# A change to a kernel

A Trainium2 kernel in Tile. Each change is traced through the code before it is run; then its result is given, and at the end why.

## The inputs

From the reference program:

~~~python
D_MODEL = 1024
BATCH = 1
SEQ = 256
DEPTH = 2
CHUNK = 64
D_MIX = D_MODEL
POOL_WINDOWS = (2, 4, 8, 16)
N_POOL_GROUPS = len(POOL_WINDOWS)
D_POOL = D_MIX // 4
POOL_GC = D_POOL // N_POOL_GROUPS
D_SGU = D_MIX // 2
SGU_HEADS = 4
SGU_HD = D_SGU // SGU_HEADS
SGU_BLOCK = 128
D_CONV = D_MIX - D_POOL - D_SGU
CONV_W = 3
D_IN = D_POOL + 2 * D_SGU + 3 * D_CONV
SPLITS = (D_POOL, D_POOL + D_SGU, D_POOL + 2 * D_SGU, D_POOL + 2 * D_SGU + D_CONV, D_POOL + 2 * D_SGU + 2 * D_CONV)
D_FF = (7 * D_MODEL) // 2
N_EXPERTS = 8
TOP_K = 2
N_DENSE = (DEPTH + 1) // 2
N_MOE = DEPTH // 2
EPS = 1e-6
kernel_name = "hybrid_pool_sgu_shortconv_moe"
_drawn_inputs = setup_inputs
def setup_inputs(seed: int = 0) -> dict:
    key = jax.random.key(seed)
    ks = jax.random.split(key, 24)
    def nrm(k, shape, scale):
        return jax.random.normal(k, shape, jnp.float32) * scale
    return {
        "x": nrm(ks[0], (BATCH, SEQ, D_MODEL), 1.0),
        "norm1_g": 1.0 + nrm(ks[1], (DEPTH, D_MODEL), 0.05),
        "w_in": nrm(ks[2], (DEPTH, D_MODEL, D_IN), D_MODEL ** -0.5),
        "pool_w": nrm(ks[3], (DEPTH, N_POOL_GROUPS, POOL_GC, POOL_GC), POOL_GC ** -0.5),
        "pool_scale": 1.0 + nrm(ks[4], (DEPTH, D_POOL), 0.1),
        "sgu_ln_g": 1.0 + nrm(ks[5], (DEPTH, D_SGU), 0.05),
        "sgu_ln_b": nrm(ks[6], (DEPTH, D_SGU), 0.02),
        "sgu_w": nrm(ks[7], (DEPTH, SGU_HEADS, SGU_BLOCK, SGU_BLOCK), SGU_BLOCK ** -0.5),
        "sgu_b": 1.0 + nrm(ks[8], (DEPTH, SGU_HEADS, SGU_BLOCK), 0.05),
        "conv_w": nrm(ks[9], (DEPTH, CONV_W, D_CONV), CONV_W ** -0.5),
        "group_g": 1.0 + nrm(ks[10], (DEPTH, D_MIX), 0.05),
        "w_out": nrm(ks[11], (DEPTH, D_MIX, D_MODEL), D_MIX ** -0.5),
        "norm2_g": 1.0 + nrm(ks[12], (DEPTH, D_MODEL), 0.05),
        "ffn_w_gate": nrm(ks[13], (N_DENSE, D_MODEL, D_FF), D_MODEL ** -0.5),
        "ffn_w_up": nrm(ks[14], (N_DENSE, D_MODEL, D_FF), D_MODEL ** -0.5),
        "ffn_w_down": nrm(ks[15], (N_DENSE, D_FF, D_MODEL), D_FF ** -0.5),
        "router_w": nrm(ks[16], (N_MOE, D_MODEL, N_EXPERTS), D_MODEL ** -0.5),
        "router_b": nrm(ks[17], (N_MOE, N_EXPERTS), 0.01),
        "moe_w_gate": nrm(ks[18], (N_MOE, N_EXPERTS, D_MODEL, D_FF), D_MODEL ** -0.5),
        "moe_w_up": nrm(ks[19], (N_MOE, N_EXPERTS, D_MODEL, D_FF), D_MODEL ** -0.5),
        "moe_w_down": nrm(ks[20], (N_MOE, N_EXPERTS, D_FF, D_MODEL), D_FF ** -0.5),
        "final_g": 1.0 + nrm(ks[21], (D_MODEL,), 0.05),
    }
def setup_inputs(seed=0):
    import zlib
    import numpy as np
    out = dict(_drawn_inputs(seed))
    spreads = {}
    factors = {'sgu_ln_b': 3.386, 'router_b': 4.577}
    for name, (base, spread) in spreads.items():
        noise = np.random.default_rng([zlib.crc32(name.encode()), seed]).standard_normal(out[name].shape)
        drawn = base * np.exp(spread * noise) if base else spread * noise
        out[name] = __import__('jax').numpy.asarray(drawn.astype(out[name].dtype))
    for name, factor in factors.items():
        out[name] = (out[name] * factor).astype(out[name].dtype)
    return out
~~~

## The kernel

This version passes the check below. Parts that the changes do not touch are left out, as marked.

~~~python
from contextlib import ExitStack
import concourse.bass as bass
import concourse.tile as tile
from concourse import mybir
from concourse._compat import with_exitstack
F32 = mybir.dt.float32
F32R = mybir.dt.float32r
BF16 = mybir.dt.bfloat16
I32 = mybir.dt.int32
AF = mybir.ActivationFunctionType
ALU = mybir.AluOpType
AX = mybir.AxisListType
PSUM = bass.MemoryType.PSUM
P = 128
D = 1024
T = 256
NB = T // P
KD = D // P
FF = 3584
NPAN = FF // 512
NE = 8
EPS = 1e-6
PAD = 16
OFF = 1000.0
NEG = -3.0e38
C_PS, C_CW, C_GA, C_GC, C_SB, C_RW = 0, 4, 16, 20, 24, 32
# ... lines 27 to 33 stand in the diff
                 w_in, w_out, w_gate, w_up, w_down, m_gate, m_up, m_down, out):
    nc = tc.nc
    NRAW, NWC, NWH = 7, 5, 8
    cst = ctx.enter_context(tc.tile_pool(name="cst", bufs=1))
    wp = ctx.enter_context(tc.tile_pool(name="wp", bufs=2))
    sb = ctx.enter_context(tc.tile_pool(name="sb", bufs=2))
    mxs = ExitStack()
    mx = mxs.enter_context(tc.tile_pool(name="mx", bufs=1))
    ps = ctx.enter_context(tc.tile_pool(name="ps", bufs=4, space=PSUM))
    def bank(tag, name):
        return ps.tile([P, 512], F32, tag=tag, name=name)
# ... lines 45 to 48 left out
    def panel_steps(n_exp):
        steps = []
        if n_exp == 1:
            flat = [(0, n) for n in range(NPAN)]
        else:
            flat = [(2 * p + j, n) for p in range(n_exp // 2) for n in range(NPAN) for j in range(2)]
        for i, (e, n) in enumerate(flat):
            last = i == len(flat) - 1
            steps.append(("G", e, n))
            if n_exp == 1 and not last and i > 0:
                steps.append(("D",) + flat[i - 1])
            steps.append(("U", e, n))
# ... lines 61 to 65 left out
    def add_ffn(steps, g, u, d):
        for kind, e, n in steps:
            src = {"G": g, "U": u, "D": d}[kind]
# ... lines 69 to 73 left out
    moe0 = 2 * len(order)
    add_ffn(moe_steps, m_gate, m_up, m_down)
    NW = len(order)
    extra = []
    HALF = (0, 2 * NW - 1)
    raws, conv, pos, slots = {}, {}, [0, 0, 0], {}
# ... lines 80 to 87 left out
    def w_dma(j, between=None):
        while pos[0] < min(j, NW):
            i = pos[0]
            tag, bufs = raw_tag(i)
# ... lines 92 to 98 left out
            for j2 in range(parts):
                q = slice(j2 * 2048 // parts, (j2 + 1) * 2048 // parts)
                nc.sync.dma_start(t[:, q], order[i][:, q])
                if between and j2 == 0:
# ... lines 103 to 105 left out
    def w_conv(j, eng=None):
        while pos[1] < min(j, 2 * NW):
            i = pos[1]
            w_dma(i // 2 + 1)
            r = raws[i // 2][:, (i % 2) * 1024:(i % 2 + 1) * 1024]
            h = wp.tile([P, 1024], F32R, tag="wh", name=f"wh{i}", bufs=NWH)
            lo = wp.tile([P, 1024], F32R, tag="wl", name=f"wl{i}", bufs=NWC)
            for q in [slice(0, 512), slice(512, 1024)] if i in HALF else [slice(0, 1024)]:
                nc.scalar.copy(h[:, q], r[:, q])
            e = eng or nc.vector
            cut = 704 if i >= 2 * NW - 4 else 1024
            e.tensor_tensor(lo[:, :cut], r[:, :cut], h[:, :cut].bitcast(F32), op=ALU.subtract)
            if cut < 1024:
                nc.gpsimd.tensor_tensor(lo[:, cut:], r[:, cut:], h[:, cut:].bitcast(F32), op=ALU.subtract)
            conv[i] = (h, lo)
            pos[1] += 1
            if i % 2:
                del raws[i // 2], r
    def piece(k, hold=False):
        i = pos[2]
        pos[2] += 1
        w_dma(NW)
# ... lines 128 to 134 stand in the diff
        first = pos[2]
        w_conv(first + NWC)
        return [piece(k, True) for _ in range(n)]
    def release(chain, n=NWC):
        with ExitStack() as st:
            for ins in chain:
                st.enter_context(tc.issue_after(ins.ins))
            w_conv(min(pos[2] + NWC, pos[1] + n))
    def mm3(o, xh, xl, wh, wl, start, stop):
        nc.tensor.matmul(o, xh, wh, start=start, stop=False)
        nc.tensor.matmul(o, xl, wh, start=False, stop=False)
        nc.tensor.matmul(o, xh, wl, start=False, stop=stop)
    xs = cst.tile([P, NB, D], F32, name="xs")
    con = cst.tile([P, N_CON], F32, name="con")
    par = cst.tile([P, C_WS], F32, name="par")
    rcnt = mx.tile([P, 2, T], F32, name="rcnt")
    wsT = mx.tile([P, 2, 4, P], F32, name="wsT")
    nc.sync.dma_start(xs[:, 0, :512], x[:P, :512])
    nc.scalar.dma_start(con[:, :P], consts[:, :P])
    nc.scalar.dma_start(par, params[:, :C_WS])
    w_dma(1, lambda: nc.sync.dma_start(xs[:, 0, 512:], x[:P, 512:]))
    nc.sync.dma_start(xs[:, 1], x[P:])
# ... lines 157 to 159 left out
    nc.sync.dma_start(con[:, P:], consts[:, P:K_RC])
    nc.sync.dma_start(rcnt, consts[:, K_RC:].rearrange("p (c t) -> p c t", c=2))
    def load_rows(l, eng):
        lnr = mx.tile([P, D], F32, tag="lnr", name=f"lnr{l}")
        eng.dma_start(lnr, rows[l].partition_broadcast(P))
        gbr = mx.tile([P, 512], F32, tag="gbr", name=f"gbr{l}")
        eng.dma_start(gbr, rows_s[l].partition_broadcast(P))
        return lnr, gbr
# ... lines 168 to 174 stand in the diff
    mhalf = cst.tile([P, 2], F32, name="mhalf")
    nc.vector.memset(mhalf, -0.5)
    nc.scalar.copy(mhalf[:, 1:2], mhalf[:, 0:1])
    ones_b = cst.tile([P, P], BF16, name="ones_b")
    nc.vector.memset(ones_b, 1.0)
    tri_b = cst.tile([P, P], BF16, name="tri_b")
    rwg = cst.tile([P, KD, NE], F32, name="rwg")
    def load_rest():
        nc.vector.tensor_copy(tri_b, con[:, K_TRI:K_TRI + P])
        nc.gpsimd.memset(wsT[64:, :, :, :64], 0.0)
        nc.vector.tensor_tensor(scg, par[:, C_PS:C_PS + 4], par[:, C_GA:C_GA + 4], op=ALU.mult)
        nc.vector.tensor_tensor(rwg, par[:, C_RW:C_RW + 64].rearrange("p (k e) -> p k e", k=KD),
                                par[:, C_N2 + 8:C_N2 + 16].unsqueeze(2).to_broadcast([P, KD, NE]), op=ALU.mult)
# ... lines 188 to 193 left out
    rb_t = cst.tile([P, NE], F32, name="rb_t")
    nc.gpsimd.dma_start(rb_t, rb.partition_broadcast(P))
    scg = cst.tile([P, 4], F32, name="scg")
    apad = mx.tile([P, 2, PAD + T], F32, name="apad")
    nc.gpsimd.memset(apad[:, :, :PAD], 0.0)
    s_t = mx.tile([P, 2, PAD + T], F32, name="s_t")
    nc.gpsimd.memset(s_t[:, :, :PAD], 0.0)
    t_t = mx.tile([P, 2, PAD + T], F32, name="t_t")
    nc.gpsimd.memset(t_t[:, :, :PAD], 0.0)
# ... lines 203 to 209 stand in the diff
        return (r, i) if ins else r
    last_junk = []
    def stats(b, nm, ins=False):
        junk = t2(f"junk{nm}{b}", BF16)
        last_junk[:] = [junk]
        ss = [col(f"ss{nm}{b}{i}") for i in range(2)]
        for i in range(2):
            q = slice(i * 512, (i + 1) * 512)
            nc.scalar.activation(junk, xs[:, b, q], AF.Square, scale=1.0 / 32.0, accum_out=ss[i])
        tot = col(f"tot{nm}{b}")
        nc.vector.scalar_tensor_tensor(tot, ss[0], EPS, ss[1], op0=ALU.add, op1=ALU.add)
        if ins:
            return (tot, *rstd_of(tot, f"rs{nm}{b}", True))
        return tot, rstd_of(tot, f"rs{nm}{b}")
    def transpose4(src, i, nm, tag="mm"):
        pt = bank(tag, f"tr{nm}")
        for c in range(4):
            nc.tensor.transpose(pt[:, c * P:(c + 1) * P], src[:, (i * 4 + c) * P:(i * 4 + c + 1) * P], ident)
        return pt
    def split(hi, lo, pt):
        return (nc.scalar.copy(hi, pt),
                nc.vector.tensor_tensor(lo, pt, hi.bitcast(F32), op=ALU.subtract))
    def big(name, dt=F32R):
        return sb.tile([P, KD, T], dt, tag="big", name=name, bufs=4)
    def scaled_T(b, nm, c0, hT, lT):
        pts = [transpose4(xs[:, b], i, f"{nm}{b}{i}").rearrange("p (c t) -> p c t", c=4) for i in range(2)]
# ... lines 236 to 245 left out
    def token_products(acc, hT, lT, groups, between=None):
        k0 = 0
        for gi, n in enumerate(groups):
            ws = group(2, n) if n > 1 else [piece(2)]
            for b in range(NB):
                tk = slice(b * P, (b + 1) * P)
                for j in range(2 * n):
                    kk = k0 + j
                    wh, wl = ws[j // 2]
# ... lines 255 to 258 left out
    def channel_products(acc, hT, lT):
        for c in range(2):
            wh, wl = piece(8)
# ... lines 262 to 277 left out
    def mixer(l, hT, lT, tots, rss, after):
        def token_panel(nm, tag):
            acc = [bank(tag, f"{nm}{l}{b}") for b in range(NB)]
            token_products(acc, hT, lT, (3, 1) if nm == "v" else (1, 1, 1, 1))
            return acc
        def channel_panel(nm, tag="mm"):
# ... lines 284 to 307 left out
        us = []
# ... lines 309 to 369 left out
        py = bank("dn", f"py{l}").rearrange("p (c t) -> p c t", c=2)
# ... lines 371 to 400 left out
        def project(acc, b, k, w, first, last):
            wh, wl = w
# ... lines 403 to 425 left out
        if l == 1:
            mxs.close()
            extra[:] = [ctx.enter_context(tc.tile_pool(name="wx", bufs=1)), pos[0]]
# ... lines 429 to 444 left out
    def dense_ffn(hT, lT, rss, after):
        gact, hTs, acc = {}, {}, {}
# ... lines 447 to 449 left out
        for kind, e, n in dense_steps:
            last = n == NPAN - 1
            if kind == "G" and n == 0:
                pp = [bank("mm", f"G0{b}") for b in range(NB)]
                token_products(pp, hT, lT, (3, 1))
                gs = []
                for b in range(NB):
                    gt = t2(f"sg0{b}")
# ... lines 458 to 460 left out
            elif kind == "G":
                for i in range(2):
                    pp = channel_products(bank("mm", f"G{n}{i}"), hT, lT)
                    gt = t2(f"sg{n}{i}")
# ... lines 465 to 467 left out
            elif kind == "U":
                for i in range(2):
                    pp = channel_products(bank("mm", f"U{n}{i}"), hT, lT)
                    if n == 0:
# ... lines 472 to 476 left out
                        gt = t2(f"sgT{i}")
                        nc.vector.tensor_tensor(v(gt), v(pt), rB, op=ALU.mult)
                    else:
                        gt = gact.pop((n, i))
                        nc.gpsimd.tensor_tensor(v(gt), v(gt), rB, op=ALU.mult)
                    nc.vector.tensor_tensor(gt, gt, pp, op=ALU.mult)
                    hh, hl = t2(f"hh{n}{i}", F32R), t2(f"hl{n}{i}", F32R)
                    split(hh, hl, gt)
                    hTs[n, i] = (v(hh), v(hl))
            else:
                if n == 0:
                    for b in range(NB):
                        for i in range(2):
                            acc[b, i] = bank("dn", f"dn{b}{i}")
                k0 = 0
                for g in (1, 3) if last else (1, 1, 1, 1):
                    ws = group(1, g) if g > 1 else [piece(1)]
                    for b in range(NB):
                        tk = slice(b * P, (b + 1) * P)
                        for j, (wh, wl) in enumerate(ws):
                            hh, hl = hTs[n, (k0 + j) // 2]
                            c = (k0 + j) % 2
                            for i in range(2):
                                q = slice(i * 512, (i + 1) * 512)
                                mm3(acc[b, i], hh[:, c, tk], hl[:, c, tk], wh[:, 0, q], wl[:, 0, q],
                                    n == 0 and k0 + j == 0, last and k0 + j == 3)
                        if last and k0 > 0:
                            with tc.high_priority():
                                for i in range(2):
                                    q = slice(i * 512, (i + 1) * 512)
                                    nc.vector.tensor_tensor(xs[:, b, q], acc[b, i], xs[:, b, q], op=ALU.add)
                            release(after(b))
                    k0 += g
    posm = cst.tile([P, NB, NE, 2], F32, name="posm")
# ... lines 511 to 517 stand in the diff
    rank = cst.tile([P, NB, NE], F32, name="rank")
    selb = cst.tile([P, NB, NE], BF16, name="selb")
    rsx = cst.tile([P, NB, 2], F32R, name="rsx")
    last_pow = []
    def route_block(b, xh, xl):
        pts = [transpose4(xs[:, b], i, f"r{b}{i}") for i in range(2)]
        xT = []
        for i in range(2):
            t = t2(f"rT{b}{i}")
            if i == 0:
                nc.scalar.copy(t, pts[i])
            else:
                nc.vector.tensor_copy(t, pts[i])
            xT.append(t.rearrange("p (c t) -> p c t", c=4))
        _, rs, pw = stats(b, "r", True)
        plt = bank("mm", f"plt{b}")
        for k in range(KD):
            nc.tensor.matmul(plt[:NE, :P], rwg[:, k], xT[k // 4][:, k % 4], start=k == 0, stop=k == KD - 1)
        lt = sb.tile([NE, P], F32, tag="lt", name=f"lt{b}")
        nc.vector.tensor_copy(lt, plt[:NE, :P])
        plb = bank("mm", f"plb{b}")
        nc.tensor.transpose(plb[:, :NE], lt, ident[:NE, :NE])
        nc.vector.scalar_tensor_tensor(lg[:, b], plb[:, :NE], rs, rb_t, op0=ALU.mult, op1=ALU.add)
        li = lg[:, b].unsqueeze(1).to_broadcast([P, NE, NE])
        lj = lg[:, b].unsqueeze(2).to_broadcast([P, NE, NE])
        gt = sb.tile([P, NE, NE], F32, tag="r64", name=f"r_gt{b}", bufs=2)
        eq = sb.tile([P, NE, NE], F32, tag="r64", name=f"r_eq{b}", bufs=2)
        nc.vector.tensor_tensor(gt, li, lj, op=ALU.is_gt)
        nc.vector.tensor_tensor(eq, li, lj, op=ALU.is_equal)
        nc.vector.tensor_tensor(eq, eq, tri8, op=ALU.mult)
        nc.vector.tensor_tensor(gt, gt, eq, op=ALU.add)
# ... lines 549 to 559 left out
        for _ in range(n):
            nc.tensor.matmul(pw, ones_b, last_junk[0], start=True, stop=True)
    def route_slots():
        pr = bank("mm", "prank")
# ... lines 564 to 574 left out
    def route_rest(pr):
        def s8(name):
            return cst.tile([P, NB, NE], F32, name=name)
        def s1(name):
            return cst.tile([P, NB, 1], F32, name=name)
        tmp, hot = s8("r_tmp"), [s8("r_o0"), s8("r_o1")]
        mx = [s1("r_m0"), s1("r_m1")]
        for r in range(2):
            nc.vector.tensor_scalar(hot[r], rank, float(r), None, op0=ALU.is_equal)
            nc.vector.tensor_tensor(tmp, hot[r], lg, op=ALU.mult)
            nc.vector.tensor_reduce(mx[r], tmp, axis=AX.X, op=ALU.add)
        ex, den, p1, p2 = s1("r_ex"), s1("r_den"), s1("r_p1"), s1("r_p2")
        nc.vector.tensor_tensor(ex, mx[1], mx[0], op=ALU.subtract)
        nc.scalar.activation(ex, ex, AF.Exp)
        nc.vector.tensor_scalar(den, ex, 1.0, None, op0=ALU.add)
        nc.vector.reciprocal(p1, den)
        nc.vector.tensor_tensor(p2, ex, p1, op=ALU.mult)
        comb = s8("r_comb")
        nc.vector.tensor_tensor(comb, hot[0], p1.to_broadcast([P, NB, NE]), op=ALU.mult)
        nc.vector.tensor_tensor(tmp, hot[1], p2.to_broadcast([P, NB, NE]), op=ALU.mult)
        nc.vector.tensor_tensor(comb, comb, tmp, op=ALU.add)
        nc.vector.tensor_copy(combx[:, :, :, 0], comb)
        nc.vector.tensor_tensor(combx[:, :, :, 1], comb, combx[:, :, :, 0].bitcast(F32), op=ALU.subtract)
        cm = cst.tile([P, 1], F32, name="r_cm")
        nc.vector.tensor_reduce(cm, pr[:, 16:24], axis=AX.X, op=ALU.max)
        nc.vector.tensor_copy(cmax, cm)
    def one_hot(p, nm):
        S = sb.tile([P, NB, 2, P], F32R, tag="S", name=f"S{nm}{p}", bufs=1)
        io = iotam.rearrange("p (h t) -> p h t", h=2).unsqueeze(1).to_broadcast([P, 2, 2, 64])
        for b in range(NB):
            nc.vector.tensor_tensor(S[:, b].rearrange("p j (h t) -> p j h t", h=2), io,
                                    posm[:, b, 2 * p:2 * p + 2].unsqueeze(3).to_broadcast([P, 2, 2, 64]),
                                    op=ALU.is_equal)
        return S
    def one_hot_T(S, e, nm):
        return slot_rest(slot_products(S, e, nm), e, nm)
    def slot_products(S, e, nm):
        j = e % 2
        pst = bank("mm", f"pst{nm}")
        for b in range(NB):
            nc.tensor.transpose(pst[:, b * P:(b + 1) * P], S[:, b, j].bitcast(F32), ident)
        for b in range(NB):
            nc.tensor.matmul(pst[:, T:T + 2], S[:, b, j], rsx[:, b], start=b == 0, stop=b == 1)
        for b in range(NB):
            nc.tensor.matmul(pst[:, T + 2:T + 4], S[:, b, j], combx[:, b, e], start=b == 0, stop=b == 1)
        return pst
    def slot_rest(pst, e, nm):
        ST = sb.tile([P, NB, P], F32R, tag="ST", name=f"ST{nm}", bufs=4)
        nc.scalar.copy(ST, pst[:, :T].rearrange("p (b t) -> p b t", b=NB))
        pv = pst[:, T:T + 4].rearrange("p (s h) -> p s h", h=2)
        rh = sb.tile([P, 2], F32, tag="rh", name=f"rh{nm}", bufs=2)
# ... lines 626 to 636 stand in the diff
        gather_low(px, i, X)
    def gather_products(S, xh, xl, i, nm, tag):
        px = bank(tag, f"px{nm}{i}").rearrange("p (c j t) -> p c j t", c=2, j=2)
        for c in range(2):
            q = slice((i * 2 + c) * P, (i * 2 + c + 1) * P)
            for b in range(NB):
                r = S[:, b].rearrange("p j t -> p (j t)")
                o = px[:, c].rearrange("p j t -> p (j t)")
                nc.tensor.matmul(o, xh[:, b, q], r, start=b == 0, stop=False)
                nc.tensor.matmul(o, xl[:, b, q], r, start=False, stop=b == 1)
        return px
# ... lines 648 to 670 stand in the diff
        nc.vector.scalar_tensor_tensor(yl, acc, rs[:, 1:2], yh.bitcast(F32), op0=ALU.mult, op1=ALU.subtract)
        return yh, yl
    def scatter(ys, i, nm):
        q = slice(i * 512, (i + 1) * 512)
        for b in range(NB):
            po = bank("mm", f"po{nm}{b}{i}")
            for m, (ST, y) in enumerate(ys):
                nc.tensor.matmul(po, ST[:, b], y[0], start=m == 0, stop=False)
                nc.tensor.matmul(po, ST[:, b], y[1], start=False, stop=m == len(ys) - 1)
# ... lines 680 to 687 stand in the diff
            before.setdefault(n, []).extend(todo)
        def pe_on(n, *todo):
            behind.setdefault(n, []).extend(todo)
        def next_piece(k):
            now[0] += 1
            for f in before.pop(now[0], []):
                f()
            return piece(k)
# ... lines 696 to 729 stand in the diff
            X[p] = x_tiles(p, "e")
        def third(e, todo):
            with tc.If(cnt[e] > 64):
                for o, a, w in todo:
                    mm(o, a, w, start=False, stop=False)
        def splits(m, i, s):
            y = {}
            def high():
                y["h"] = t2(f"yhe{m}{i}", F32R)
                nc.scalar.activation(y["h"], acc[m][i], AF.Copy, scale=rs[m][:, 1:2])
            def low():
                y["l"] = t2(f"yle{m}{i}", F32R)
                nc.vector.scalar_tensor_tensor(y["l"], acc[m][i], rs[m][:, 1:2], y["h"].bitcast(F32),
                                               op0=ALU.mult, op1=ALU.subtract)
            on(s, high)
            on(s + 1, low)
            return y
        def scatters(ys, i, s, nm):
            q = slice(i * 512, (i + 1) * 512)
            for b in range(NB):
                o = {}
                def products(b=b, o=o):
                    o["p"] = bank("mm", f"po{nm}{b}{i}")
                    for k, (m, y) in enumerate(ys):
                        mm(o["p"], ST[m][:, b], y["h"], start=k == 0, stop=False)
                        mm(o["p"], ST[m][:, b], y["l"], start=False, stop=k == len(ys) - 1)
                def add(b=b, o=o):
                    nc.vector.tensor_tensor(xs[:, b, q], o.pop("p"), xs[:, b, q], op=ALU.add)
                pe_on(s + b, products)
                on(s + b + 2, add)
        def chunk(p, i, s):
            o = {}
            def products():
                o["p"] = gather_products(Sp[p], xh, xl, i, f"e{p}", "mm")
            pe_on(s, products)
            on(s + 1, lambda: gather_high(o["p"], i, X[p]))
            on(s + 2, lambda: gather_low(o.pop("p"), i, X[p]))
        def slots(p, s):
            for j in range(2):
                e, o = 2 * p + j, {}
# ... lines 770 to 776 stand in the diff
            begin(0)
            for i in range(4):
                gather(Sp[0], xh, xl, i, X[0], "e0", "dn")
            nc.vector.tensor_scalar(heavy, light, -1.0, 1.0, op0=ALU.mult, op1=ALU.add)
            nc.vector.tensor_copy(cnti, pr[:, 16:24])
# ... lines 782 to 790 stand in the diff
            p, j = e // 2, e % 2
            pp = bank("mm", f"{kind}e{e}{n}")
            todo = []
# ... lines 794 to 860 stand in the diff
                    elif 2 <= n < 6:
                        chunk(p + 1, n - 2, s + D0 + 1)
                    elif n == 6:
                        for m in range(2):
                            on(s + G0 + 2 + 2 * m, lambda e=e, p=p, m=m: fold_high(X[p + 1], e + 1 + m))
                            on(s + G0 + 3 + 2 * m, lambda e=e, p=p, m=m: fold_low(X[p + 1], e + 1 + m))
                        slots(p + 1, s + D0)
                if j == 1 and n == 0 and p > 0:
                    for i in range(2):
                        ys = [(m, splits(m, i, s + (U0 + 1 if i else G0 + 1))) for m in (e - 3, e - 2)]
                        scatters(ys, i, s + (D0 if i else U0), f"e{e}")
                if e == NE - 1 and n == 5:
                    fin = extra[0].tile([P, D], F32, tag="rx", name="fin", bufs=1)
                    nc.scalar.dma_start(fin, rows[2].partition_broadcast(P))
                    fin_row[:] = [fin[:, :512], fin[:, 512:]]
# ... lines 876 to 887 stand in the diff
    def finish(nm):
        q = [slice(i * 512, (i + 1) * 512) for i in range(2)]
        xg = []
        for b in range(NB):
            t = t2(f"xf{nm}{b}")
            nc.gpsimd.tensor_tensor(t, xs[:, b, q[0]], fin_row[0], op=ALU.mult)
            xg.append(t)
        junk = [t2(f"fj{nm}{i}", BF16) for i in range(2)]
        ss = [[col(f"fs{nm}{b}{i}") for i in range(2)] for b in range(NB)]
        for i in range(2):
            for b in range(NB):
                nc.scalar.activation(junk[i], xs[:, b, q[i]], AF.Square, scale=1.0 / 32.0, accum_out=ss[b][i])
        rs = []
        for b in range(NB):
            tot = col(f"ft{nm}{b}")
            nc.vector.scalar_tensor_tensor(tot, ss[b][0], EPS, ss[b][1], op0=ALU.add, op1=ALU.add)
            rs.append(rstd_of(tot, f"fr{nm}{b}"))
        for b in range(NB):
            o = [t2(f"o{nm}{b}{i}") for i in range(2)]
            nc.scalar.activation(o[0], xg[b], AF.Copy, scale=rs[b])
            nc.vector.scalar_tensor_tensor(o[1], xs[:, b, q[1]], rs[b], fin_row[1], op0=ALU.mult, op1=ALU.mult)
            for i in range(2):
                (nc.scalar if i else nc.sync).dma_start(out[b * P:(b + 1) * P, q[i]], o[i])
    def overflow(xh, xl):
        cm = nc.values_load(cmax[0:1, 0:1], min_val=0, max_val=T)
        with tc.If(cm > P):
            nc.vector.tensor_scalar(posm, posm, -float(P), None, op0=ALU.add)
            for e in range(NE):
                if e % 2 == 0:
                    S = one_hot(e // 2, "v")
# ... lines 918 to 924 stand in the diff
                    nc.sync.dma_start(r, src)
                    res = []
                    for i in range(2):
                        h = wp.tile([P, 1024], F32R, tag="wh", name="vwh", bufs=NWH)
                        lo = wp.tile([P, 1024], F32R, tag="wl", name="vwl", bufs=NWC)
                        split(h, lo, r[:, i * 1024:(i + 1) * 1024])
                        res.append((h.rearrange("p (k n) -> p k n", k=k), lo.rearrange("p (k n) -> p k n", k=k)))
                    return res
                for n in range(NPAN):
                    pp = []
                    for wsrc in (m_gate, m_up):
                        pq = bank("mm", f"vp{e}{n}")
                        pp.append(pq)
                        for kh in range(2):
                            ws = conv3(wsrc[(e * NPAN + n) * 2 + kh], 2)
# ... lines 940 to 946 stand in the diff
                    pt = transpose4(ht, 0, f"v{e}{n}").rearrange("p (c t) -> p c t", c=4)
                    hh = t2(f"vhh{e}{n}", F32R).rearrange("p (c t) -> p c t", c=4)
                    hl = t2(f"vhl{e}{n}", F32R).rearrange("p (c t) -> p c t", c=4)
                    split(hh, hl, pt)
                    for kb in range(2):
                        halves = e == NE - 1 and n == NPAN - 1
                        ws = conv3(m_down[(e * NPAN + n) * 2 + kb], 2 if halves else 1)
                        for j in range(4):
                            kk, i = (j, kb) if halves else (kb * 2 + j // 2, j % 2)
                            h, lo = (t[:, j % 2] if halves else t[:, 0, i * 512:(i + 1) * 512] for t in ws[j // 2])
                            mm3(acc[i], hh[:, kk], hl[:, kk], h, lo, n == 0 and kk == 0, n == NPAN - 1 and kk == 3)
                for i in range(2):
                    scatter([(ST, y_split(acc[i], rs, i, f"v{e}"))], i, f"v{e}")
            finish("v")
    def entry(nm, c0):
        hT, lT = big(f"hT{nm}"), big(f"lT{nm}")
# ... lines 963 to 971 left out
    hT, lT, st, after = entry("a", C_N1)
# ... lines 973 to 979 left out
    hT, lT, st, _ = nxt
    nxt = entry("c", C_N1 + 8)
    dense_ffn(hT, lT, of(st, 1), nxt[3])
    hT, lT, st, _ = nxt
    xh = sb.tile([P, NB, D], F32R, tag="big", name="xh", bufs=4)
    xl = sb.tile([P, NB, D], F32R, tag="big", name="xl", bufs=4)
# ... lines 986 to 990 left out
    with tc.high_priority():
        pr = route_slots()
# ... lines 993 to 997 left out
def kernel(**inputs):
# ... lines 999 to 1003 left out
    def up_blocks(w):
        n, _, c = w.shape
        a = w.reshape(n, 2, 4, P, c // 512, 512).transpose(0, 4, 1, 3, 2, 5)
        return cc(a).reshape(-1, P, 2048)
    def down_blocks(w):
        n, r, _ = w.shape
        a = w.reshape(n, r // 256, 2, P, 1024).transpose(0, 1, 3, 2, 4)
        return cc(a).reshape(-1, P, 2048)
    def col_blocks(w):
        return cc(w.reshape(KD, P, 2, P).transpose(1, 2, 0, 3)).reshape(1, P, 2048)
# ... lines 1014 to 1019 left out
    par = np.zeros((P, N_PAR), np.float32)
    for l in range(2):
        for c in range(2):
            q = slice(c * P, (c + 1) * P)
# ... lines 1024 to 1027 left out
                par[:, C_CW + l * 6 + j * 2 + c] = f["conv_w"][l, j, q]
        par[:, C_SB + l * 4:C_SB + l * 4 + 4] = f["sgu_b"][l].T
    for c0, nm in ((C_N1, "norm1_g"), (C_N2, "norm2_g")):
        par[:, c0:c0 + 16] = f[nm].reshape(2, KD, P).transpose(2, 0, 1).reshape(P, 16)
    par[:, C_RW:C_RW + 64] = f["router_w"][0].reshape(KD, P, NE).transpose(1, 0, 2).reshape(P, 64)
    par[:, C_WS:] = f["sgu_w"].transpose(3, 0, 1, 2).reshape(P, -1)
    con = np.zeros((P, N_CON + 2 * T), np.float32)
    con[:, K_ID:K_ID + P] = np.eye(P)
# ... lines 1036 to 1042 stand in the diff
            con[h * 64:(h + 1) * 64, K_RC + c * T:K_RC + (c + 1) * T] = 1.0 / np.minimum(np.arange(T) + 1, win)
    ff_gate, ff_up = (np.concatenate([col_blocks(f[n][0, :, c:c + 256]) for c in range(0, FF, 256)])
                      for n in ("ffn_w_gate", "ffn_w_up"))
    ff_gate[:2] = up_blocks(f["ffn_w_gate"][:, :, :512])
    m_down = down_blocks(f["moe_w_down"][0])
    m_down[-2:] = cc(f["moe_w_down"][0, -1, -512:].reshape(4, P, 2, 512).transpose(2, 1, 0, 3)).reshape(2, P, 2048)
    arrays = {
        "x": f["x"].reshape(T, D),
        "rows": np.stack([np.concatenate([f["sgu_ln_g"][l], f["sgu_ln_b"][l]]) for l in range(2)]
# ... lines 1052 to 1054 left out
        "consts": con,
        "pool_w": f["pool_w"],
        "rb": f["router_b"][0],
        "w_in": np.concatenate(parts),
# ... lines 1059 to 1068 left out
    args = [nc.dram_tensor(k, v.shape, mybir.dt.from_np(v.dtype), kind="ExternalInput").ap()
            for k, v in arrays.items()]
    args.append(nc.dram_tensor("out_0_dram", (T, D), F32, kind="ExternalOutput").ap())
# ... lines 1072 to 1075 left out
~~~

## The check

Each version is built for the chip and then run in the instruction-level simulator with its race detector on. The run must end, and the outputs must be finite and agree with the reference within bounds. A version can fail by a data race, a semaphore race, a deadlock, NaN or inf, wrong values, a read of memory that it has not written, or a refusal by the build. The simulator fills memory that was never written with NaN and refuses most reads of bytes that still belong to an earlier tile. Tile gives a tile its slot at its first write; tiles of one tag take their slots in the order in which the code first writes them, while other ready work may be reordered; a deadlock over slots is found when the kernel is built.

## Change 1, to the kernel above

~~~diff
--- before.py
+++ after.py
@@ -27,7 +27,7 @@
 C_N1, C_N2 = 96, 112
 C_WS = 128
 N_PAR = C_WS + 2 * 4 * P
-K_ID, K_IO, K_TRI, K_T8, K_SW, K_RC = 0, P, 2 * P, 3 * P, 3 * P + 64, 4 * P + 64
+K_ID, K_IO, K_TRI, K_T8, K_SW, K_RC = 0, P, 2 * P, 3 * P, 3 * P + 64, 4 * P
 N_CON = K_RC
 @with_exitstack
 def trunk_kernel(ctx, tc, x, rows, rows_s, params, consts, pool_w, rb,
@@ -128,7 +128,7 @@
         if hold:
             assert i < pos[1]
         else:
-            w_conv(i + NWC)
+            w_conv(min(i + NWC, i - (i - moe0) % 4 + NWH) if i >= moe0 else i + NWC)
         h, lo = conv.pop(i)
         return (h.rearrange("p (k n) -> p k n", k=k), lo.rearrange("p (k n) -> p k n", k=k))
     def group(k, n):
@@ -168,7 +168,7 @@
     mix_rows = [load_rows(0, nc.sync)]
     ident = con[:, K_ID:K_ID + P]
     iotam = con[:, K_IO:K_IO + P]
-    swap = con[:, K_SW:K_SW + P]
+    pairs = con[:, K_SW:K_SW + 64]
     tri8 = con[:, K_T8:K_T8 + 64].rearrange("p (j i) -> p j i", j=8)
     ones = mx.tile([P, P], F32, name="ones")
     nc.vector.memset(ones, 1.0)
@@ -203,7 +203,7 @@
     def col(name):
         return sb.tile([P, 1], F32, tag="col", name=name, bufs=24)
     def t2(name, dt=F32):
-        return sb.tile([P, 512], dt, tag="t2", name=name, bufs=10)
+        return sb.tile([P, 512], dt, tag="t2", name=name, bufs=6)
     def rstd_of(ms, name, ins=False):
         r = col(name)
         i = nc.gpsimd.tensor_tensor(r, ms, mhalf[:, :1], op=ALU.pow)
@@ -511,7 +511,6 @@
     combx = cst.tile([P, NB, NE, 2], F32R, name="combx")
     light = cst.tile([P, NE], F32, name="light")
     heavy = cst.tile([P, NE], F32, name="heavy")
-    nlight = cst.tile([P, NE], F32, name="nlight")
     cnti = cst.tile([P, NE], I32, name="cnti")
     cmax = cst.tile([P, 1], I32, name="cmax")
     lg = cst.tile([P, NB, NE], F32, name="lg")
@@ -626,11 +625,7 @@
         rs = sb.tile([P, 2], F32, tag="rsl", name=f"rsl{nm}", bufs=4)
         nc.vector.tensor_copy(rh, pv[:, :, 0])
         nc.vector.tensor_tensor(rs, rh, pv[:, :, 1], op=ALU.add)
-        et = sb.tile([P, P], F32, tag="et", name=f"et{nm}", bufs=1)
-        nc.vector.scalar_tensor_tensor(et, swap, light[:, e:e + 1], ident, op0=ALU.mult, op1=ALU.add)
-        E = sb.tile([P, P], F32, tag="E", name=f"E{nm}", bufs=4)
-        nc.vector.tensor_scalar(E, et, rs[:, :1], None, op0=ALU.mult)
-        return ST, rs, E
+        return ST, rs
     def gather(S, xh, xl, i, X, nm, tag="mm"):
         px = gather_products(S, xh, xl, i, nm, tag)
         gather_high(px, i, X)
@@ -648,23 +643,23 @@
     def gather_high(px, i, X):
         for c in range(2):
             g = par[:, C_N2 + 8 + i * 2 + c:C_N2 + 9 + i * 2 + c]
-            nc.scalar.activation(X[0][:, i * 2 + c], px[:, c], AF.Copy, scale=g)
+            nc.scalar.activation(X[0][:, :, i * 2 + c], px[:, c], AF.Copy, scale=g)
     def gather_low(px, i, X):
         for c in range(2):
             g = par[:, C_N2 + 8 + i * 2 + c:C_N2 + 9 + i * 2 + c]
-            nc.vector.scalar_tensor_tensor(X[1][:, i * 2 + c], px[:, c], g,
-                                           X[0][:, i * 2 + c].bitcast(F32), op0=ALU.mult, op1=ALU.subtract)
+            nc.vector.scalar_tensor_tensor(X[1][:, :, i * 2 + c], px[:, c], g,
+                                           X[0][:, :, i * 2 + c].bitcast(F32), op0=ALU.mult, op1=ALU.subtract)
     def fold_high(X, e):
-        q = (slice(None), slice(None), e % 2, slice(64, P))
+        q = (slice(None), e % 2, slice(None), slice(64, P))
         nc.scalar.activation(X[0][q], X[0][q].bitcast(F32), AF.Copy, scale=heavy[:, e:e + 1])
     def fold_low(X, e):
-        q = (slice(None), slice(None), e % 2, slice(64, P))
+        q = (slice(None), e % 2, slice(None), slice(64, P))
         nc.vector.scalar_tensor_tensor(X[0][q], X[1][q].bitcast(F32), light[:, e:e + 1], X[0][q].bitcast(F32),
                                        op0=ALU.mult, op1=ALU.add)
     def x_tiles(p, nm):
         if p % 2 and nm == "e":
-            return [extra[0].tile([P, KD, 2, P], F32R, tag="xo", name=f"x{nm}{p}{i}", bufs=2) for i in range(2)]
-        return [sb.tile([P, KD, 2, P], F32R, tag="big", name=f"x{nm}{p}{i}", bufs=4) for i in range(2)]
+            return [extra[0].tile([P, 2, KD, P], F32R, tag="xo", name=f"x{nm}{p}{i}", bufs=2) for i in range(2)]
+        return [sb.tile([P, 2, KD, P], F32R, tag="big", name=f"x{nm}{p}{i}", bufs=4) for i in range(2)]
     def y_split(acc, rs, i, nm):
         yh, yl = t2(f"yh{nm}{i}", F32R), t2(f"yl{nm}{i}", F32R)
         nc.scalar.activation(yh, acc, AF.Copy, scale=rs[:, 1:2])
@@ -680,8 +675,13 @@
             nc.vector.tensor_tensor(xs[:, b, q], po, xs[:, b, q], op=ALU.add)
     fin_row = []
     def moe(xh, xl, pr):
-        gs, us, hTs, acc = {}, {}, {}, {}
-        X, ST, rs, E, Sp, cnt = {}, {}, {}, {}, {}, {}
+        acc = {}
+        gs, us, hf = (sb.tile([P, w], F32, tag=m, name=m, bufs=1) for m, w in (("gs", 512), ("us", 512), ("hf", 256)))
+        hh, hl = (sb.tile([P, 512], F32R, tag=m, name=m, bufs=1) for m in ("hh", "hl"))
+        def cols(t, w):
+            return t.rearrange("p (c t) -> p c t", t=w)
+        X, ST, rs, Sp, cnt, cntA, cntD = {}, {}, {}, {}, {}, {}, {}
+        EN = mybir.EngineType
         mm = nc.tensor.matmul
         before, behind, now = {}, {}, [-1]
         def on(n, *todo):
@@ -696,34 +696,35 @@
         def piece_done():
             for f in behind.pop(now[0], []):
                 f()
-        def turn(e, n, s, pe, late):
-            b = {}
+        def turn(e, n, s, pe, late, hh, hl):
             def turned():
-                g, u = gs.pop((e, n)), us.pop((e, n))
-                b["g"], b["u"] = bank("mm", f"gt{e}{n}"), bank("mm", f"ut{e}{n}")
-                for src, o in ((g, b["g"]), (u, b["u"])):
-                    for c in range(4):
-                        q = slice(c * P, (c + 1) * P)
-                        mm(o[:, q], src[:, q], E[e], start=True, stop=True)
-            def silu():
-                b["sg"] = t2(f"esg{e}{n}")
-                nc.scalar.activation(b["sg"], b.pop("g"), AF.Silu)
-            def times():
-                b["h"] = t2(f"eh{e}{n}")
-                nc.vector.tensor_tensor(b["h"], b.pop("u"), b.pop("sg"), op=ALU.mult)
-            def high():
-                b["hh"] = t2(f"ehh{e}{n}", F32R)
-                nc.scalar.copy(b["hh"], b["h"])
-            def low():
-                b["hl"] = t2(f"ehl{e}{n}", F32R)
-                nc.vector.tensor_tensor(b["hl"], b["h"], b["hh"].bitcast(F32), op=ALU.subtract)
-            def fold_h():
-                hh, hl, h = (b.pop(k).rearrange("p (c t) -> p c t", c=4) for k in ("hh", "hl", "h"))
-                nc.vector.scalar_tensor_tensor(hh[:, :, 64:], hh[:, :, 64:].bitcast(F32), nlight[:, e:e + 1],
-                                               h[:, :, 64:], op0=ALU.mult, op1=ALU.add)
-                hTs[e, n] = (hh, hl)
+                with tc.If(cnt[e] > 64) as c:
+                    for i in range(4):
+                        q = slice(i * P, (i + 1) * P)
+                        nc.tensor.transpose(turn_t[:, q], gs[:, q], ident)
+                with c.Else():
+                    for i in range(8):
+                        mm(turn_t[:, i * 64:(i + 1) * 64], (us if i > 3 else gs)[:, i % 4 * P:(i % 4 + 1) * P], pairs,
+                           start=True, stop=True)
+            def first():
+                with tc.If(cntA[e] > 64) as c:
+                    nc.scalar.copy(hh, turn_t)
+                with c.Else():
+                    nc.scalar.activation(hf, turn_t[:, :256], AF.Silu)
+            def second():
+                with tc.If(cntD[e] > 64) as c:
+                    nc.vector.tensor_tensor(hl, turn_t, hh.bitcast(F32), op=ALU.subtract)
+                with c.Else():
+                    nc.vector.tensor_tensor(hf, turn_t[:, 256:], hf, op=ALU.mult)
+            def third_():
+                with tc.If(cntA[e] <= 64):
+                    nc.scalar.copy(cols(hh, P)[:, :, :64], cols(hf, 64))
+            def fourth():
+                with tc.If(cntD[e] <= 64):
+                    nc.vector.tensor_tensor(cols(hh, P)[:, :, 64:], cols(hf, 64), cols(hh, P)[:, :, :64].bitcast(F32),
+                                            op=ALU.subtract)
             pe_on(s + pe, turned)
-            for d, f in zip(late, (silu, times, high, low, fold_h)):
+            for d, f in zip(late, (first, second, third_, fourth)):
                 on(s + d, f)
         def begin(p):
             Sp[p] = one_hot(p, "e")
@@ -770,7 +771,7 @@
                 def products(e=e, o=o):
                     o["p"] = slot_products(Sp[p], e, f"e{e}")
                 def rest(e=e, o=o):
-                    ST[e], rs[e], E[e] = slot_rest(o.pop("p"), e, f"e{e}")
+                    ST[e], rs[e] = slot_rest(o.pop("p"), e, f"e{e}")
                 pe_on(s + 2 * j, products)
                 on(s + 2 * j + 1, rest)
         with tc.high_priority():
@@ -782,9 +783,15 @@
             for e in range(2):
                 fold_high(X[0], e)
                 fold_low(X[0], e)
-        nc.vector.tensor_scalar(nlight, light, -1.0, None, op0=ALU.mult)
         for e in range(NE):
-            cnt[e] = nc.values_load(cnti[0:1, e:e + 1], engines=[mybir.EngineType.PE], min_val=0, max_val=T)
+            cnt[e], cntA[e], cntD[e] = (nc.values_load(cnti[0:1, e:e + 1], engines=[t], min_val=0, max_val=T)
+                                        for t in (EN.PE, EN.Activation, EN.DVE))
+        turn_t = bank("mm", "turn_t")
+        nc.vector.memset(turn_t, 0.0)
+        for t in (gs, us, hf):
+            nc.gpsimd.memset(t, 0.0)
+        for t in (hh, hl):
+            nc.gpsimd.tensor_copy(t, gs)
         flat = [(e, n) for kind, e, n in moe_steps if kind == "G"]
         G0, U0, D0 = 0, 4, 8
         def gate_up(kind, e, n):
@@ -794,67 +801,71 @@
             for kh in range(4):
                 wh, wl = next_piece(2)
                 for k in range(2):
-                    mm(pp, X[p][0][:, kh * 2 + k, j], wh[:, k], start=kh + k == 0, stop=False)
-                    todo.append((pp, X[p][1][:, kh * 2 + k, j], wh[:, k]))
+                    mm(pp, X[p][0][:, j, kh * 2 + k], wh[:, k], start=kh + k == 0, stop=False)
+                    todo.append((pp, X[p][1][:, j, kh * 2 + k], wh[:, k]))
                 for k in range(1 if kh == 3 else 2):
-                    mm(pp, X[p][0][:, kh * 2 + k, j], wl[:, k], start=False, stop=False)
+                    mm(pp, X[p][0][:, j, kh * 2 + k], wl[:, k], start=False, stop=False)
                 if kh < 3:
                     piece_done()
             third(e, todo)
-            mm(pp, X[p][0][:, KD - 1, j], wl[:, 1], start=False, stop=True)
+            mm(pp, X[p][0][:, j, KD - 1], wl[:, 1], start=False, stop=True)
             piece_done()
-            t = t2(f"e{kind}{e}{n}")
-            nc.scalar.copy(t, pp)
-            (gs if kind == "G" else us)[e, n] = t
+            if kind == "G":
+                with tc.If(cntA[e] > 64) as c:
+                    nc.scalar.activation(gs, pp, AF.Silu, scale=rs[e][:, :1])
+                with c.Else():
+                    nc.scalar.activation(gs, pp, AF.Copy, scale=rs[e][:, :1])
+                return
+            with tc.If(cntA[e] <= 64):
+                nc.scalar.activation(us, pp, AF.Copy, scale=rs[e][:, :1])
+            with tc.If(cntD[e] > 64):
+                nc.vector.scalar_tensor_tensor(gs, pp, rs[e][:, :1], gs, op0=ALU.mult, op1=ALU.mult)
         def down(e, n):
             if n == 0:
                 acc[e] = [bank("dn", f"edn{e}{i}") for i in range(2)]
-            hh, hl = hTs.pop((e, n))
             todo = []
             for kk in range(4):
                 wh, wl = next_piece(1)
                 for i in range(2):
                     q = slice(i * 512, (i + 1) * 512)
-                    mm(acc[e][i], hh[:, kk], wh[:, 0, q], start=n == 0 and kk == 0, stop=False)
-                    todo.append((acc[e][i], hl[:, kk], wh[:, 0, q]))
+                    mm(acc[e][i], cols(hh, P)[:, kk], wh[:, 0, q], start=n == 0 and kk == 0, stop=False)
+                    todo.append((acc[e][i], cols(hl, P)[:, kk], wh[:, 0, q]))
                 if kk < 3:
                     for i in range(2):
-                        mm(acc[e][i], hh[:, kk], wl[:, 0, i * 512:(i + 1) * 512], start=False, stop=False)
+                        mm(acc[e][i], cols(hh, P)[:, kk], wl[:, 0, i * 512:(i + 1) * 512], start=False, stop=False)
                     piece_done()
             third(e, todo)
             for i in range(2):
-                mm(acc[e][i], hh[:, 3], wl[:, 0, i * 512:(i + 1) * 512], start=False, stop=n == NPAN - 1)
+                mm(acc[e][i], cols(hh, P)[:, 3], wl[:, 0, i * 512:(i + 1) * 512], start=False, stop=n == NPAN - 1)
             piece_done()
-        def down_last(e, n):
-            hh, hl = hTs.pop((e, n))
+        def down_last(e, n, hh, hl):
             for i in range(2):
                 todo = []
                 for j2 in range(2):
                     wh, wl = next_piece(2)
                     for k in range(2):
                         kk = j2 * 2 + k
-                        mm(acc[e][i], hh[:, kk], wh[:, k], start=False, stop=False)
-                        todo.append((acc[e][i], hl[:, kk], wh[:, k]))
+                        mm(acc[e][i], cols(hh, P)[:, kk], wh[:, k], start=False, stop=False)
+                        todo.append((acc[e][i], cols(hl, P)[:, kk], wh[:, k]))
                     for k in range(2 - j2):
-                        mm(acc[e][i], hh[:, j2 * 2 + k], wl[:, k], start=False, stop=False)
+                        mm(acc[e][i], cols(hh, P)[:, j2 * 2 + k], wl[:, k], start=False, stop=False)
                     if j2 == 0:
                         piece_done()
                 third(e, todo)
-                mm(acc[e][i], hh[:, 3], wl[:, 1], start=False, stop=True)
+                mm(acc[e][i], cols(hh, P)[:, 3], wl[:, 1], start=False, stop=True)
                 piece_done()
                 y = y_split(acc[e][i], rs[e], i, f"e{e}")
                 scatter([(ST[e], y)], i, "l")
-        EN = mybir.EngineType
         with tc.manual_schedule(engines={EN.PE, EN.Activation, EN.DVE, EN.SP}):
             for it, (e, n) in enumerate(flat):
                 p, j = e // 2, e % 2
                 s = now[0] + 1
                 last = it == len(flat) - 1
                 if it > 0:
-                    turn(*flat[it - 1], s, G0, (G0 + 1, G0 + 2, G0 + 3, U0, U0 + 1))
+                    turn(*flat[it - 1], s, G0, (G0 + 1, G0 + 2, G0 + 3, U0), hh, hl)
                 if it == 0:
-                    on(s + G0 + 2, lambda: route_rest(pr))
-                    slots(0, s + U0)
+                    on(s + G0, lambda: route_rest(pr))
+                    slots(0, s + G0)
                 if j == 1 and p + 1 < NE // 2:
                     if n == 1:
                         on(s + D0, lambda p=p: begin(p + 1))
@@ -876,12 +887,15 @@
                 gate_up("G", e, n)
                 gate_up("U", e, n)
                 if last:
-                    turn(e, n, s, D0, (D0 + 1, D0 + 1, D0 + 2, D0 + 3, D0 + 3))
+                    h_l = sb.tile([P, 4, 512], F32R, tag="big", name="h_l", bufs=4)
+                    nc.gpsimd.tensor_copy(h_l[:, 0:2], xs[:, :, :512])
+                    hh_l, hl_l = h_l[:, 0], h_l[:, 1]
+                    turn(e, n, s, D0, (D0 + 1, D0 + 1, D0 + 2, D0 + 3), hh_l, hl_l)
                 if it > 0:
                     down(*flat[it - 1])
             for i in range(2):
                 scatters([(e - 1, splits(e - 1, i, now[0] + 1 + i))], i, now[0] + 2 + i, f"e{e - 1}")
-            down_last(e, n)
+            down_last(e, n, hh_l, hl_l)
             for k in sorted(set(before) | set(behind)):
                 for f in behind.pop(k, []) + before.pop(k, []):
                     f()
@@ -918,7 +932,7 @@
                     X = x_tiles(e // 2, "v")
                     for i in range(4):
                         gather(S, xh, xl, i, X, f"v{e}")
-                ST, rs, _ = one_hot_T(S, e, f"v{e}")
+                ST, rs = one_hot_T(S, e, f"v{e}")
                 acc = [bank("dn", f"vdn{e}{i}") for i in range(2)]
                 def conv3(src, k):
                     r = wp.tile([P, 2048], F32, tag="raw", name="vraw", bufs=NRAW)
@@ -940,7 +954,7 @@
                             for k in range(4):
                                 kk = kh * 4 + k
                                 h, lo = ws[k // 2]
-                                mm3(pq, X[0][:, kk, e % 2], X[1][:, kk, e % 2], h[:, k % 2], lo[:, k % 2], kk == 0, kk == KD - 1)
+                                mm3(pq, X[0][:, e % 2, kk], X[1][:, e % 2, kk], h[:, k % 2], lo[:, k % 2], kk == 0, kk == KD - 1)
                     gt, ht = t2(f"vsg{e}{n}"), t2(f"vh{e}{n}")
                     nc.scalar.activation(gt, pp[0], AF.Silu, scale=rs[:, :1])
                     nc.vector.scalar_tensor_tensor(ht, pp[1], rs[:, :1], gt, op0=ALU.mult, op1=ALU.mult)
@@ -1036,7 +1050,7 @@
     con[:, K_IO:K_IO + P] = np.arange(P) - OFF
     con[:, K_T8:K_T8 + 64] = np.tril(np.ones((8, 8)), -1).reshape(1, 64)
     con[:, K_TRI:K_TRI + P] = np.triu(np.ones((P, P)), 1)
-    con[:, K_SW:K_SW + P] = np.roll(np.eye(P), 64, axis=1)
+    con[:, K_SW:K_SW + 64] = np.tile(np.eye(64), (2, 1))
     for c in range(2):
         for h in range(2):
             win = 2 ** (1 + c * 2 + h)
~~~

### Trace

1. The diff, in order.
- Constants: `K_RC` moves from 4P+64 to 4P, `swap` [P,P] becomes `pairs` [P,64], and the host fills stacked `np.eye(64)`.
- `piece`: a new bound on conversions (tags `wh` 8, `wl` 5).
- `t2`: 10 slots become 6.
- `nlight`, `et` and `E` are removed; `slot_rest` returns two values.
- X goes from [P,KD,2,P] to [P,2,KD,P].
- `moe`: fixed tiles `gs`, `us`, `hf`, `hh`, `hl`; registers `cntA`, `cntD`; one long-lived `mm` bank `turn_t`; `turn` and the gate/up evacuation branch on three engines.
- `slots(0)` and `route_rest` run earlier. The last turn uses `h_l` in tag `big`.

2. Constants. `K_SW` = 448, and 448+64 = 512 = `K_RC` = `N_CON`. Ident is 0..127, iota 128..255, tri 256..383, `tri8` 384..447 and `pairs` 448..511. Nothing overlaps. `con[:, P:]` takes `consts[:, P:K_RC]`, so `pairs` is loaded. The host array is `N_CON + 2 * T` wide and `rcnt` reads from `K_RC`, which agrees.

3. `piece`. With q=(i-moe0)%4 the second term is i-q+8: i+8, i+7, i+6, i+5. The minimum is always i+5, the old value. Does `wh` stay safe while `third` reads a whole group? Converting i+4 takes the slot of i-4, which lies before group start i-q ≥ i-3. PE has already been given all its reads. Closed.

4. X layout. `gather_high` writes `X[0][:, :, i*2+c]`, shape [P,2,P], from `px[:, c]`, [P,2,P]. Folds take (`:`, e%2, `:`, 64:), shape [P,8,64], on both operands. `gate_up` reads `[:, j, kh*2+k]`, and overflow reads `[:, e % 2, kk]`. Every index site that shows is converted.

5. Light arithmetic. Formerly turned = g.T @ (rs·(I+swap)), and columns 64+ of hh became h−hh. Now `gs` is pp·rs by row, and `pairs` sums rows r and r+64 into column r. Matmuls i=0..3 fill columns 0..255 from `gs`; i=4..7 fill 256..511 from `us`. `first` gives silu in `hf` [P,256], `second` multiplies by `turn_t[:, 256:]`, `third_` writes the rounded value to columns :64 of each block of 128, and `fourth` writes hf−hh to 64:. This is the same packing. Eight `start=True` matmuls share one bank, but none accumulates and clearing bits leaves data, as the Trainium skill's PSUM page says. Values agree.

6. Heavy arithmetic. G: gs=silu(pp·rs). U: the DVE line gives gs=(pp·rs)·gs. Four fp32 transposes follow, then hh=copy and hl=turn_t−hh. This is correct, and `us` is not read. Each DVE instruction here has one PSUM tensor input. Gpsimd touches only SBUF.

7. Are conditional writes preceded by initial ones? `turn_t`, `gs`, `us` and `hf` are memset; `hh` and `hl` are copied from `gs`. `h_l[:, 0:2]` is copied from finite `xs`, shape [P,2,512] on both sides. `hl` is read only under `cnt[e] > 64`, after a heavy turn wrote it. `hh` is fully written in both modes: heavy whole, light :64 and 64:. Closed.

8. Hazards on single-slot tiles. In iteration it, turned (behind piece 0) reads gs/us; G's evacuation writes gs after piece 3. `hh` is written at 1..4 and read by `down` at 8..11; the next write is at 1 of the next iteration, after those PE reads are emitted. Every wait points at work emitted earlier. Branches of one `If` stay on one engine, and the three registers come from the same `cnti`, so the engines choose alike. ACT and DVE both read `turn_t`, one bank; `second` depends on `first` through hf or hh, and the bank is also one tracked tile. No unordered pair.

9. `rs` timing. At it=0 `route_rest` runs before piece 0, `slot_products` for e=0 behind 0, `rest` before 1, and G's evacuation follows piece 3, so `rs[0]` exists. e=1: behind 2 and before 3, used in it=1. Later pairs: products behind 8 and 10, rest before 9 and 11, all inside n=6, j=1, before the next pair's gate.

10. `mm` banks: four, `turn_t` holding one.
- it=0: `turn_t`, `pr` (released by `route_rest` before piece 0), pp, pst make 4 at most.
- n=0, j=1, p>0: G's pp is evacuated after piece 3. Behind 4 po0 joins `turn_t` and U's pp (3); behind 5 po1 makes 4. `add` at 6 and 7 frees them. At 8 and 9 U's pp is gone.
- Chunks (behind 9) and slots (8, 10) need one bank while no pp is open.
- Tail: `turn_t` has its last read at D0+1 and is free. Behind the second `down_last` piece i0b0 is written; the printed scatter's banks are added out at once. Then i0b1 and i1b0 make 3; `add` i0b0 precedes the fourth piece; i1b1 makes 3 again, leaving one for the final scatter, whose adds follow at once. No cycle.

11. `t2` with 6 slots inside `manual_schedule`, where order is fixed. At n=0, j=1: i=0 takes 2 highs at 1 and 2 lows at 2 (4 live). i=1 highs at 5 make 6. i=1 lows at 6 need two more; i=0's last readers are products b=1, emitted behind piece 5, so they precede. Exactly six, and it fits. Tail: i0 h,l, i1 h, then yh,yl is 5; i1 low before the third piece makes at most 6, and the scatter that frees yh,yl is already emitted.

12. `t2` in the dense part. At the last panel, possibly four tiles of `hTs[5]` plus two `sg6` are live when hh60 wants a slot. The order of the final D steps is in lines left out. Even with D5 after U6, its matmuls need only `hTs[5]`, weights and `acc`, none of which waits for hh60, and the scheduler may run other ready work. Routing: the `plt` matmuls free the two `rT` without needing junk. U0: sg00 and sg01 are freed by the transposes before sgT1. The mixer's `t2` uses are not printed, so that part stays open.

13. `h_l` is 4·512·4 = 8192 bytes, equal to a `big` slot. X[2] was last read in pair 2 and X[3] is in `xo`, so two `big` slots are free beside xh and xl. `finish` holds xf 2, junk 2 and o 2 = 6; the next o pair follows the junk's last write. SBUF change: −8192 −2048 −512 −256 −32 +9216, a decrease.

14. Weighing. No printed line gives wrong values, an unwritten read or a cycle. The riskiest new access is the pair of i=1 low tiles under six `t2` slots beside a pinned `turn_t`; `pe_on(s + b, products)` for b=1 at 5, ahead of `on(s + 1, low)` at 6, closes it. Residual risk: slot demand in the unprinted mixer, and branches on ACT and DVE. The forecast is a pass.

Verdict before the run: it passes the check (chance of passing: 77 in 100).

### Result

The version passed the check. It also gave the right result on a Trainium2 chip.

## Why change 1 passed

A near version deadlocked:

~~~text
DeadlockException: Deadlock detected!
Tile yle70_14182 (needed by I-14184, InstTensorScalarPtr from kernel.py::666) is waiting for a slot of tag 't2' of pool 'sb' (bufs=6); all of that tag's slots are held by hh_l_14086, hl_l_14087, yhe60_14159, yhe61_14167, yhe70_14181, yle60_14165.
If the tiles on a line above must be live at the same time, raise bufs= for their tag or give some of them another tag.
  line 1086, in kernel: with tile.TileContext(nc) as tc:
~~~

From that version to this one:

~~~diff
--- before.py
+++ after.py
@@ -888,7 +888,7 @@
                 gate_up("U", e, n)
                 if last:
-                    hh_l, hl_l = t2("hh_l", F32R), t2("hl_l", F32R)
-                    for t in (hh_l, hl_l):
-                        nc.gpsimd.tensor_copy(t, xs[:, 0, :512])
+                    h_l = sb.tile([P, 4, 512], F32R, tag="big", name="h_l", bufs=4)
+                    nc.gpsimd.tensor_copy(h_l[:, 0:2], xs[:, :, :512])
+                    hh_l, hl_l = h_l[:, 0], h_l[:, 1]
                     turn(e, n, s, D0, (D0 + 1, D0 + 1, D0 + 2, D0 + 3), hh_l, hl_l)
                 if it > 0:
~~~

The change cuts `t2` to `bufs=6`, and the easiest place to break is the tail under `tc.manual_schedule`. Before the third `down_last` piece, `yhe60`, `yle60`, `yhe61`, `yhe70`, `yle70` and `yle61` can all hold slots: at most six, since the scatter that frees `yhe70` and `yle70` is already emitted. The last turn needs its own high and low tiles, because `down(*flat[it - 1])` still reads `hh` while that turn is written. The line `h_l = sb.tile([P, 4, 512], F32R, tag="big", name="h_l", bufs=4)` takes them from `big`, where X[2]'s two slots are finished with and X[3] lies in `xo`.

The near version drew `hh_l` and `hl_l` from `t2`. The second half of `down_last` still reads them, so with `yhe60`, `yle60`, `yhe61` and `yhe70` they held all six when `yle70` asked. The scatter needs `yle70`. The second block's products, which would free `yhe60` and `yle60`, are emitted on PE behind that scatter, as are the `down_last` reads of `hh_l`. The message names the tag and its holders; this order comes from the code. The deciding rule, a slot at the first write and a cycle found at build, comes from the stated check and the message.

The trace in hindsight. The forecast was right. Step 11 decided it: its tail count, five tiles and then six with the i=1 low, recounts correctly, and step 13 places `h_l` in `big`. Step 14 names the i=1 low tiles of the ordinary pair as riskiest. That place also reaches six, when its i=1 highs join the four i=0 tiles, but the near run broke in the tail, where moving `h_l` back into `t2` brings the demand at `yle70` to seven. Step 12 left the mixer's `t2` uses and the order of the last dense steps open as left-out lines; the build settles both for slots. The passing run also settles the doubt about branches on ACT and DVE, in the simulator and in the reported chip run.

To carry over. When a tag's `bufs` is cut in a kernel with a fixed schedule, list the live tiles of that tag at the tail as well as in the steady loop, and count any tile still read by later matmuls. If the count exceeds `bufs`, raise `bufs` or move a tile that outlives the peak to another tag with a free slot, such as one whose earlier tiles are already dead.
